# A change to a kernel

A Trainium2 kernel in Tile. Each change is traced through the code before it is run; then its result is given, and at the end why.

## The inputs

From the reference program:

~~~python
D_MODEL = 1024
BATCH = 1
SEQ = 512
DEPTH = 1
CHUNK = 64
QBLOCK = 128
SB_HEADS = 8
SB_HEAD_DIM = 64
SB_WIDTH = SB_HEADS * SB_HEAD_DIM
HG_HEADS = 8
HG_KDIM = 64
HG_VDIM = 64
HG_WIDTH = HG_HEADS * HG_KDIM
HG_VWIDTH = HG_HEADS * HG_VDIM
N_BRANCHES = 2
N_GROUPS = 4
EXPERTS_PER_GROUP = 4
N_EXPERTS = N_GROUPS * EXPERTS_PER_GROUP
TOP_K_INNER = 2
D_EXPERT = 512
IN_COLS = 3 * SB_WIDTH + 2 * HG_WIDTH + 2 * HG_VWIDTH + N_BRANCHES * D_MODEL
EPS = 1e-6
MEM_LEN = 256
RET_HEADS = 8
RET_DK = 64
RET_DV = 64
RET_CHUNK = 128
RET_WIDTH = RET_HEADS * RET_DV
RET_THETA_BASE = 10000.0
DIFF_HEADS = 4
DIFF_DQK = 64
DIFF_DV = 2 * DIFF_DQK
DIFF_WIDTH = DIFF_HEADS * DIFF_DV
Q_BLOCK = 128
MIX_WIDTH = RET_WIDTH + DIFF_WIDTH
RET_QK_COLS = RET_HEADS * RET_DK
DIFF_QK_COLS = DIFF_HEADS * 2 * DIFF_DQK
IN_SIZES = (RET_QK_COLS, RET_QK_COLS, RET_WIDTH, RET_WIDTH, DIFF_QK_COLS, DIFF_QK_COLS, DIFF_WIDTH)
XATTN_HEADS = 4
XATTN_DH = D_MODEL // XATTN_HEADS
def setup_inputs(seed=0):
    out = dict(first_inputs(seed))
    for name, value in second_inputs(seed + 1).items():
        if name != "x":
            out[name + "_2"] = value
    return out
def setup_inputs(seed=0):
    import zlib
    import numpy as np
    out = dict(_drawn_inputs(seed))
    spreads = {}
    factors = {'hg_norm_g': 3.816,
     'b_router_group': 3.286,
     'b_router_expert': 4.951,
     'diff_q_gain_2': 5.593,
     'diff_k_gain_2': 4.491,
     'diff_subln_2': 6.119,
     'group_scale_2': 4.301,
     'norm_x_2': 8.0,
     'norm_mem_2': 8.0,
     'xq_gain_2': 8.0,
     'xk_gain_2': 8.0,
     'norm_ffn_2': 13.956}
    for name, (base, spread) in spreads.items():
        noise = np.random.default_rng([zlib.crc32(name.encode()), seed]).standard_normal(out[name].shape)
        drawn = base * np.exp(spread * noise) if base else spread * noise
        out[name] = __import__('jax').numpy.asarray(drawn.astype(out[name].dtype))
    for name, factor in factors.items():
        out[name] = (out[name] * factor).astype(out[name].dtype)
    return out
~~~

## The kernel

This version passes the check below. Parts that the changes do not touch are left out, as marked.

~~~python
import math
from contextlib import ExitStack
import numpy as np
import concourse.bass as bass
import concourse.tile as tile
from concourse import mybir
F32 = mybir.dt.float32
F32R = mybir.dt.float32r
BF = mybir.dt.bfloat16
U8 = mybir.dt.uint8
I32 = mybir.dt.int32
AF = mybir.ActivationFunctionType
OP = mybir.AluOpType
AX = mybir.AxisListType.X
PSUM = bass.MemoryType.PSUM
DRAM = bass.MemoryType.DRAM
D = 1024
S = 512
NT = 4
EPS = 1e-6
NEG = -1e30
NEXP = 16
HID = 2816
CAP = 96
OVER = 10
NSL = 12
NRX = 8
NRX2 = 12
def shape_constants():
# ... lines 30 to 32 left out
    f32 = np.float32
    c["ident"] = (p == f).astype(f32)
    c["ones64"] = (p // 64 == f // 64).astype(f32)
    c["tri"] = (p >= f).astype(f32)
# ... lines 37 to 44 left out
    c["eid"] = np.broadcast_to(np.arange(16)[None, :], (128, 16)).astype(f32)
    names = ["ident", "ones64", "tri", "strict", "neg_sb", "neg_df", "slot", "tok", "eid", "spare"]
    off, o = {}, 0
    for n in names:
# ... lines 49 to 66 left out
    lev = np.ascontiguousarray(np.concatenate(masks, 1), dtype=f32)
    return {"c_small": small, "c_big": big, "c_mask": lev}, off
CONSTS, OFF = shape_constants()
def bcast_row(ap, n):
    return bass.AP(tensor=ap.tensor, offset=ap.offset, ap=[[0, 128], [1, n]])
def body(tc, a, out):
    nc = tc.nc
    V, A, T, G = nc.vector, nc.scalar, nc.tensor, nc.gpsimd
    es = ExitStack()
    def pool(name, bufs, side=None, space=None, stack=None):
        kw = {}
        if side:
            kw["side"] = side
        if space is not None:
            kw["space"] = space
        return (stack or es).enter_context(tc.tile_pool(name=name, bufs=bufs, **kw))
    def order(later, earlier):
        tc.add_manual_dep(later.ins, earlier.ins.name,
                          mybir.DependencyInfo(mybir.DependencyClass.NoSync, mybir.DependencyReason.DATA),
                          reason="order")
    cp = pool("cp", 1)
    sp = pool("sp", 2)
    wp = pool("wp", 1)
    hp = pool("hp", 1)
    ps = pool("ps", 1, space=PSUM)
    dp = pool("dp", 1, space=DRAM)
    banks = [ExitStack(), None]
    def four_banks(name, pairs=0):
        banks[0].close()
        banks[1] = (pool(name, 1, space=PSUM, stack=banks[0]), 4 - 2 * pairs, pairs)
    four_banks("at0")
    def psum(tag, name="ps"):
        if tag == "at":
            return banks[1][0].tile([128, 512], F32, name=name, tag="at", bufs=banks[1][1])
        return ps.tile([128, 512], F32, name=name, tag=tag, bufs=2)
    def psum2(tag="at2"):
        return banks[1][0].tile([128, 2, 512], F32, name=tag, tag=tag, bufs=banks[1][2])
    def new_hT():
        return (hp.tile([128, 8, S], F32R, name="hTh"), hp.tile([128, 8, S], F32R, name="hTl"))
    x_in = a["x"][0]
    st1 = ExitStack()
    jp = pool("j1", 2, side="right", stack=st1)
    ini = ExitStack()
    ip = pool("ip", 1, side="right", stack=ini)
    csm = ip.tile([128, CONSTS["c_small"].shape[1]], F32, name="csm")
    def gain_row(n):
        g = sp.tile([128, D], F32, name="gain", bufs=1)
        nc.scalar.dma_start(g, bcast_row(a[n], D))
        return g
    xin = [jp.tile([128, D], F32, name="xin", bufs=4) for _ in range(NT)]
    g1 = sp.tile([128, D], F32, name="gain", bufs=1)
    nc.sync.dma_start(xin[0], x_in[0:128, :])
    nc.sync.dma_start(g1, bcast_row(a["ln1_g"], D))
    nc.scalar.dma_start(csm[:, :128], a["c_small"][:, :128])
    raw0 = []
    for t in range(1, NT):
        nc.sync.dma_start(xin[t], x_in[t * 128:(t + 1) * 128, :])
        if t > 1:
            raw0.append(wp.tile([128, 8, 128], F32, name="wraw", tag="wraw", bufs=3))
            c0 = 2048 + (t - 2) * 128
            nc.sync.dma_start(raw0[-1], a["w_in"][0][:, c0:c0 + 128].rearrange("(k p) c -> p k c", p=128))
    nc.sync.dma_start(csm[:, 128:], a["c_small"][:, 128:])
    def cs(n):
        o, w = OFF[n]
        return csm[:, o:o + w]
    epsc = cp.tile([128, 1], F32, name="epsc")
    V.memset(epsc, EPS)
    onec = cp.tile([128, 1], F32, name="onec")
    V.memset(onec, 1.0)
    def ln_exp_tables():
        return tc.keep_in_program_order(A.preload_act_table_set("natural_log_exp_and_others"))
    ln_exp_tables()
    ident = cp.tile([128, 128], F32, name="ident")
    V.tensor_copy(ident, cs("ident"))
    CE = 1024
    def split(src, nk, ncol, raw=None, after=None, new=None, tags=(("whi", 4), ("wlo", 4))):
        if raw is not None:
            w = raw
        else:
            w = new(nk, ncol) if new else wp.tile([128, nk, ncol], F32, name="wraw", tag="wraw", bufs=3)
            nc.sync.dma_start(w, src)
        hi, lo = (wp.tile([128, nk, ncol], F32R, name=t, tag=t, bufs=n) for t, n in tags)
        i1 = A.copy(hi, w)
        i2 = V.tensor_sub(lo, w, hi.bitcast(F32))
        if after:
            order(i1, after[0])
            order(i2, after[1])
        last_split[:] = [i1, i2]
        return hi, lo
    last_split = []
    def load(w2, k0, nk, c0, ncol, after=None, new=None):
        return split(w2[k0 * 128:(k0 + nk) * 128, c0:c0 + ncol].rearrange("(k p) c -> p k c", p=128), nk, ncol,
                     after=after, new=new)
    def parts(x):
        return [q if isinstance(q, list) else [q[:, k, :] for k in range(q.shape[1])] for q in x]
    def mm3(o, lh, ll, rh, rl, first, last):
        T.matmul(o, lh, rh, start=first, stop=False)
        T.matmul(o, lh, rl, start=False, stop=False)
        T.matmul(o, ll, rh, start=False, stop=last)
    def ws(w2, nk, c0, ntile, x, n, evac, lead=0, raws=()):
        xh, xl = parts(x)
        per = CE // (nk * 128)
        got = []
        for j in range(ntile):
            if j % per == 0:
                if j // per < len(raws):
                    got = [split(None, nk, per * 128, raws[j // per])]
                else:
                    got = [load(w2, 0, nk, c0 + j * 128, min(per, ntile - j) * 128)]
            wh, wl = got[0]
            cc = slice((j % per) * 128, (j % per) * 128 + 128)
            if j < lead:
                if j == 0:
                    firsts = []
                o = psum("mm")
                firsts.append((o, wh, wl, cc))
                if j == lead - 1:
                    for hf in range(2):
                        t0, t1 = hf * n // 2, (hf + 1) * n // 2
                        for o, wh, wl, cc in firsts:
                            for k in range(nk):
                                mm3(o[:, t0:t1], wh[:, k, cc], wl[:, k, cc], xh[k][:, t0:t1], xl[k][:, t0:t1],
                                    k == 0, k == nk - 1)
                    for i, f in enumerate(firsts):
                        evac(i, f[0][:, :n])
                continue
            o = psum("mm")
            for k in range(nk):
                mm3(o[:, :n], wh[:, k, cc], wl[:, k, cc], xh[k][:, :n], xl[k][:, :n], k == 0, k == nk - 1)
            evac(j, o[:, :n])
    def ts(w2, nk, c0, ntok, x, evac, by_token=True, tag="mm", after=None, korder=None, new=None):
        xh, xl = parts(x)
        kk = CE // 512
        ks = korder or list(range(0, nk, kk))
        def part(o, w, k0, t):
            wh, wl = w
            for k in range(kk):
                mm3(o, xh[k0 + k][:, t * 128:(t + 1) * 128], xl[k0 + k][:, t * 128:(t + 1) * 128],
                    wh[:, k, :], wl[:, k, :], k0 == ks[0] and k == 0, k0 == ks[-1] and k == kk - 1)
        if by_token:
            ch = [load(w2, k0, kk, c0, 512, after, new) for k0 in ks]
            for t in range(ntok):
                o = psum(tag)
                for k0, w in zip(ks, ch):
                    part(o, w, k0, t)
                evac(t, o)
        else:
            o = [psum(tag[t] if isinstance(tag, list) else tag) for t in range(ntok)]
            for k0 in ks:
                w = load(w2, k0, kk, c0, 512, after, new)
                for t in range(ntok):
                    part(o[t], w, k0, t)
            for t in range(ntok):
                evac(t, o[t])
    def hilo(hi, lo, src):
        A.copy(hi, src)
        last_lo[:] = [V.tensor_sub(lo, src, hi.bitcast(F32))]
    last_lo = []
    def normed(xrow, g, p, pre=None):
        ss = sp.tile([128, 1], F32, name="ss", bufs=4)
        lr = sp.tile([128, 1], F32, name="lnr", bufs=4)
        q = sp.tile([128, 1], F32, name="rstd", bufs=4)
        j = p.tile([128, D], F32, name="hn", bufs=2)
        if pre is None:
            A.activation(j, xrow, AF.Square, accum_out=ss)
        else:
            A.activation(j[:, 512:], xrow[:, 512:], AF.Square, accum_out=ss)
        A.activation(lr, ss, AF.Ln, bias=epsc if pre is None else pre, scale=1.0 / D)
        A.activation(q, lr, AF.Exp, scale=-0.5)
        h = p.tile([128, D], F32, name="hn", bufs=2)
        for c in (0, 512):
            V.scalar_tensor_tensor(h[:, c:c + 512], xrow[:, c:c + 512], q, g[:, c:c + 512], op0=OP.mult, op1=OP.mult)
        return h
    def half_ss(xrow, p):
        ss = sp.tile([128, 1], F32, name="ss", bufs=4)
        j = p.tile([128, 512], F32, name="hj", bufs=1)
        A.activation(j, xrow[:, :512], AF.Square, accum_out=ss)
        pre = sp.tile([128, 1], F32, name="pre", bufs=4)
        V.tensor_scalar(pre, ss, 1.0 / D, EPS, op0=OP.mult, op1=OP.add)
        return pre
    def transposed(h, t, put, tag="tp"):
        for c0 in (0, 4):
            o = psum(tag).rearrange("p (c t) -> p c t", c=4)
            for c in range(4):
                T.transpose(o[:, c, :], h[:, (c0 + c) * 128:(c0 + c + 1) * 128], ident)
            put(c0, t, o)
    def put_hT(hT):
        def f(c0, t, o):
            hilo(hT[0][:, c0:c0 + 4, t * 128:(t + 1) * 128], hT[1][:, c0:c0 + 4, t * 128:(t + 1) * 128], o)
        return f
    def rms_bcast(m, n, p, w=S, rbufs=2, name="rb"):
        q = p.tile([128, S], F32, name=name, bufs=rbufs)[:, :w]
        A.activation(q, m, AF.Ln, bias=epsc, scale=1.0 / n)
        A.activation(q, q, AF.Exp, scale=-0.5)
        return q
    def sums(tag, ones, *sq):
        w = sq[0].shape[1]
        m = psum2()[:, 0, :w] if tag == "at2" else psum(tag)[:, :w]
        for i, q in enumerate(sq):
            T.matmul(m, ones, q, start=(i == 0), stop=(i == len(sq) - 1))
        return m
    hT = new_hT()
    for t in range(NT):
        transposed(normed(xin[t], g1, jp), t, put_hT(hT))
    ones64r = cp.tile([128, 128], F32R, name="ones64r")
    order(V.tensor_copy(ones64r, cs("ones64")), last_lo[0])
    ones64 = ones64r.bitcast(F32)
    eid = cp.tile([128, 16], F32, name="eid")
    order(V.tensor_copy(eid, cs("eid")), last_lo[0])
    spare = cp.tile([128, 1], F32, name="spare")
    order(V.tensor_copy(spare, cs("spare")), last_lo[0])
    rows = ip.tile([128, 128], F32, name="rows")
    G.memset(rows, 0.0)
    RO = {}
    r = 0
    for n, cnt in (("hg_norm_g", 4), ("hg_lb_logits", 8), ("group_scale_2", 8), ("xq_gain_2", 2),
                   ("xk_gain_2", 2), ("diff_subln_2", 1)):
        RO[n] = r
        ap = a[n]
        nc.gpsimd.dma_start(rows[r:r + cnt, :], bass.AP(tensor=ap.tensor, offset=ap.offset, ap=[[128, cnt], [1, 128]]))
        r += cnt
    for n in ("diff_q_gain_2", "diff_k_gain_2"):
        RO[n] = r
        ap = a[n]
        nc.gpsimd.dma_start(rows[r:r + 1, :], bass.AP(tensor=ap.tensor, offset=ap.offset, ap=[[0, 1], [0, 2], [1, 64]]))
        r += 1
    pr = psum("tp")
    T.transpose(pr[:, :128], rows, ident)
    cols = cp.tile([128, 128], F32, name="cols")
    order(V.tensor_copy(cols, pr[:, :128]), last_lo[0])
    def col(n, i=0):
        return cols[:, RO[n] + i:RO[n] + i + 1]
    identb = cp.tile([128, 128], BF, name="identb")
    order(V.tensor_copy(identb, ident), last_lo[0])
    negsb = cp.tile([128, 128], BF, name="negsb")
    order(V.tensor_copy(negsb, cs("neg_sb")), last_lo[0])
    negdf = cp.tile([128, 128], F32, name="negdf")
    order(V.tensor_copy(negdf, cs("neg_df")), last_lo[0])
    strictb = cp.tile([128, 128], BF, name="strictb")
    order(V.tensor_copy(strictb, cs("strict")), last_lo[0])
    slotb = cp.tile([128, 128], BF, name="slotb")
    order(V.tensor_copy(slotb, cs("slot")), last_lo[0])
    tokb = cp.tile([128, NT, 3], BF, name="tokb")
    order(V.tensor_copy(tokb, cs("tok").rearrange("p (b c) -> p b c", c=3)), last_lo[0])
    onesb = cp.tile([128, 128], BF, name="onesb")
    G.memset(onesb, 1.0)
    tri = cp.tile([128, 128], F32R, name="tri")
    order(V.tensor_copy(tri, cs("tri")), last_lo[0])
    onesr = cp.tile([128, 128], F32R, name="onesr")
    order(V.tensor_copy(onesr, onesb), last_lo[0])
    onesf = onesr.bitcast(F32)
    lo_ = RO["hg_lb_logits"]
    l0, l1 = cols[:, lo_:lo_ + 4], cols[:, lo_ + 4:lo_ + 8]
    lbt = cp.tile([128, 5, 4], F32, name="lbt")
# ... lines 321 to 327 left out
    V.tensor_mul(lb, le0, lmx)
    V.tensor_scalar(oml, lb, -1.0, 1.0, op0=OP.mult, op1=OP.add)
    lv = ip.tile([128, 4, 64], F32, name="lv")
    nc.gpsimd.dma_start(lv, bcast_row(a["diff_lambda_2"], 256).rearrange("p (i d) -> p i d", i=4))
    lp = ip.tile([128, 2, 64], F32, name="lp")
    lv2 = lv.rearrange("p (i j) d -> p i j d", j=2)
    order(V.tensor_mul(lp, lv2[:, :, 0, :], lv2[:, :, 1, :]), last_lo[0])
    ls = cp.tile([128, 2], F32, name="ls")
    V.reduce_sum(ls, lp, axis=AX)
    A.activation(ls, ls, AF.Exp)
    lam = cp.tile([128, 1], F32, name="lam")
    V.scalar_tensor_tensor(lam, ls[:, 0:1], 0.2, ls[:, 1:2], op0=OP.add, op1=OP.subtract)
    gdf = cp.tile([128, 4], F32, name="gdf")
    V.tensor_scalar(gdf, cols[:, RO["group_scale_2"] + 4:RO["group_scale_2"] + 8], col("diff_subln_2"), 1.0 - 0.2,
                    op0=OP.mult, op1=OP.mult)
    gq8 = cp.tile([128, 1], F32, name="gq8")
    V.tensor_scalar(gq8, col("diff_q_gain_2"), 0.125, None, op0=OP.mult)
    ini.close()
    st1.close()
    at = ExitStack()
    yp = pool("yp", 1, stack=at)
    yhg = [yp.tile([128, 4, S], F32R, name=f"yhg{i}") for i in range(2)]
    ysb = [yp.tile([128, 4, S], F32R, name=f"ysb{i}") for i in range(2)]
    slp = pool("slp", 1, stack=at)
    mask = yp.tile([128, S], F32, name="mask")
    G.memset(mask[:, 128:], 0.0)
    V.tensor_copy(mask[:, :128], negsb)
    def slot(name):
        return slp.tile([128, S], F32, name=name, tag="sl", bufs=NSL)
    def slots2(name):
        return slp.tile([128, 2, S], F32, name=name, tag="sl2", bufs=4)
# ... lines 359 to 361 left out
    segf = hg.tile([128, S], F32, name="lf", bufs=1)
    nc.scalar.dma_start(segf, a["c_big"][:, 0:S])
    seg = hg.tile([128, S], BF, name="seg")
    V.tensor_copy(seg, segf)
    mk = hg.tile([128, 5, 8, 64], U8, name="mk")
    mf = hg.tile([128, S], F32, name="lf", bufs=1)[:, :320]
# ... lines 368 to 370 left out
    hgt = hg.tile([128, 4, S], F32, name="hgt")
    def ev_f(t, o):
        s = slot("hk")
        hk[t] = s
        A.activation(s, o, AF.Sigmoid)
        V.tensor_scalar(s, s, oml[:, t:t + 1], lb[:, t:t + 1], op0=OP.mult, op1=OP.add)
    def ev_q(t, o):
        hqq[t] = slots2("hq")
        for h in range(2):
            q = hqq[t][:, h, :]
            hq[2 * t + h] = q
            G.memset(q[64 - 64 * h:128 - 64 * h, :], 0.0)
            A.activation(q[64 * h:64 * h + 64, :], o[64 * h:64 * h + 64, :], AF.Silu)
    def ev_g(t, o):
        A.copy(hgt[:, t, :], o)
    def ev_i(t, o):
        hv[t] = slot("hv")
        A.copy(hv[t], o)
    ws(w_in, 8, 2048, 4, hT, S, ev_f, lead=2, raws=raw0)
    ws(w_in, 8, 1536, 4, hT, S, ev_q)
    pre_le = ln_exp_tables()
    for t in range(4):
        lf = hg.tile([128, S], F32, name="lf", bufs=1)
        order(A.activation(lf, hk[t], AF.Ln), pre_le)
        hc[t] = slot("hc")
        V.tensor_tensor_scan(hc[t], seg, lf, 0.0, op0=OP.mult, op1=OP.add)
        V.tensor_scalar(hk[t], hk[t], -1.0, 1.0, op0=OP.mult, op1=OP.add)
    ts(w_in, 8, 2560, 4, hT, ev_i)
    ws(w_in, 8, 3072, 4, hT, S, ev_g)
    order(A.activation(hgt.rearrange("p t s -> p (t s)"), hgt.rearrange("p t s -> p (t s)"), AF.Silu), pre_le)
    ln_exp_tables()
    KT = [hg.tile([128, S], F32, name=f"KT{i}") for i in range(2)]
    QT = [hg.tile([128, 2, 256], F32, name=f"QT{i}") for i in range(2)]
    ST = [hg.tile([128, 3, 128], F32, name=f"ST{i}") for i in range(2)]
    for z in KT + QT + ST:
        G.memset(z, 0.0)
    def halves(ap, m):
        return ap.rearrange("p (g h i) -> p g h i", h=2, i=m)
    def blocks(ap):
        return ap.rearrange("p (b t) -> p b t", b=4)
    turn = [0]
    def hgrn_pair(t):
        std = hg.tile([128, 2, 4, 128], F32, name="std", bufs=2)
        cum, k = hc[t], hk[t]
        tot = [cum[:, b * 128 + 127:b * 128 + 128] for b in range(4)]
        for h in range(2):
            o = blocks(psum("at"))
            for b in range(4):
                T.matmul(o[:, b, :], k[:, b * 128:(b + 1) * 128], hq[2 * t + h][:, b * 128:(b + 1) * 128],
                         start=True, stop=True)
            V.tensor_mul(std[:, h], o, ident[:, None, :].to_broadcast([128, 4, 128]))
        for lev, m in enumerate((1, 2, 4, 8, 16, 32, 64)):
            i = turn[0] % 2
            turn[0] += 1
            K_, Q_ = KT[i], QT[i]
            ng = S // (2 * m)
            cv = halves(cum, m)
            e = hg.tile([128, S], F32, name="e", bufs=2)
            ev = halves(e, m)
            if m > 1:
# ... lines 431 to 434 left out
                V.tensor_mul(halves(K_, m)[:, :, 0, :], halves(k, m)[:, :, 0, :], ev[:, :, 0, :])
            else:
                V.tensor_sub(ev[:, :, 1, :], cv[:, :, 1, :], cv[:, :, 0, :])
                A.activation(ev[:, :, 1, :], ev[:, :, 1, :], AF.Exp)
                V.tensor_copy(halves(K_, m)[:, :, 0, :], halves(k, m)[:, :, 0, :])
            V.tensor_mul(Q_.rearrange("p h (g i) -> p h g i", i=m),
                         hqq[t].rearrange("p h (g two i) -> p h g two i", two=2, i=m)[:, :, :, 1, :],
                         ev[:, None, :, 1, :].to_broadcast([128, 2, ng, m]))
            o = psum("at").rearrange("p (h t) -> p h t", h=2)
            for b in range(4):
                T.matmul(o[:, :, b * 64:(b + 1) * 64], K_[:, b * 128:(b + 1) * 128], Q_[:, :, b * 64:(b + 1) * 64],
                         start=True, stop=True)
            if m <= 8:
                V.copy_predicated(halves(std.rearrange("p h b t -> p (h b t)"), m)[:, :, 1, :],
                                  mk[:, lev].rearrange("p b (g i) -> p (b g) i", i=m),
                                  o.rearrange("p h (g i) -> p (h g) i", i=m))
            else:
                sv = std.rearrange("p h b t -> p (h b) t")
                ob = o.rearrange("p h (b t) -> p (h b) t", b=4)
# ... lines 454 to 458 left out
        e = hg.tile([128, S], F32, name="e", bufs=2)
# ... lines 460 to 463 left out
        dec = hg.tile([128, 2, 1], F32, name="dec", bufs=2)
        A.activation(dec, blocks(cum)[:, 1:3, 127:128], AF.Exp)
        e = hg.tile([128, S], F32, name="e", bufs=2)
        A.activation(e[:, 0:384], cum[:, 128:512], AF.Exp)
        qd = hg.tile([128, 384], F32, name="qd", bufs=1)
        for h in range(2):
            p_ = slice(64 * h, 64 * h + 64)
            V.tensor_mul(qd[p_, :], hq[2 * t + h][p_, 128:512], e[p_, 0:384])
        kp = psum("at")[:, 0:384]
        for b in range(3):
            T.transpose(kp[:, b * 128:(b + 1) * 128], K_[:, b * 128:(b + 1) * 128], ident)
        kt = hg.tile([128, 384], F32, name="kt", bufs=1)
        A.copy(kt, kp)
        kv = blocks(psum("at"))
        for b in range(3):
            T.matmul(kv[:, b, :], kt[:, b * 128:(b + 1) * 128], hv[b][:, t * 128:(t + 1) * 128], start=True, stop=True)
        for b in range(3):
            for h in range(2):
                p_ = slice(64 * h, 64 * h + 64)
                if b == 0:
                    V.tensor_copy(st[p_, 0, p_], kv[p_, 0, p_])
                else:
                    V.scalar_tensor_tensor(st[p_, b, p_], st[p_, b - 1, p_], dec[p_, b - 1, :], kv[p_, b, p_],
                                           op0=OP.mult, op1=OP.add)
        o = psum("tp")
        for b in range(4):
            cc = slice(b * 128, (b + 1) * 128)
# ... lines 491 to 495 left out
        sq = hg.tile([128, S], F32, name="sq", bufs=1)
        A.activation(sq, o, AF.Square)
        rb = rms_bcast(sums("at", ones64, sq), 64, hg, rbufs=1)
        y = hg.tile([128, S], F32, name="sq", bufs=1)
        V.scalar_tensor_tensor(y, o, col("hg_norm_g", t), rb, op0=OP.mult, op1=OP.mult)
        V.tensor_mul(y, y, hgt[:, t, :])
        hilo(yhg[0][:, t, :], yhg[1][:, t, :], y)
# ... lines 503 to 505 left out
    def ev_sq(t0):
        def f(t, o):
            sq_[t0 + t] = slot("sq")
            A.activation(sq_[t0 + t], o, AF.Copy, scale=0.125)
        return f
    def ev_sk(t0):
        def f(t, o):
            sk_[t0 + t] = slot("sk")
            last_sk[:] = [A.copy(sk_[t0 + t], o)]
        return f
    def ev_sv(t, o):
        sv_[t] = slot("sv")
        A.copy(sv_[t], o)
    last_sk = []
    ts(w_in, 8, 1024, 4, hT, ev_sv)
    for t in range(4):
        ws(w_in, 8, t * 128, 1, hT, S, ev_sq(t))
        ws(w_in, 8, 512 + t * 128, 1, hT, S, ev_sk(t))
    hgst.close()
    sbst = ExitStack()
# ... lines 526 to 529 left out
    def sb_pair(t):
        y = psum("tp", name="ysbp")
        z, ph, pl = {}, {}, {}
        for j in (3, 2, 1, 0):
            c0, n = 128 * j, S - 128 * j
            o = psum2("sc")[:, :, :n]
            for h in range(2):
                T.matmul(o[:, h], sk_[t][hs[h], c0:c0 + 128], sq_[t][hs[h], c0:], start=True, stop=True)
            z[j] = sb.tile([128, 2, n], F32, name=f"z{j}", bufs=2 if j > 1 else 1)
            V.tensor_add(z[j], o, mask[:, None, :n].to_broadcast([128, 2, n]))
            ph[j], pl[j] = (sb.tile([128, 2, n], F32R, name=f"p{q}{j}", bufs=2 if j > 1 else 1) for q in "hl")
            e = sb.tile([128, 2, S], F32, name="ea", bufs=2)[:, :, :n]
# ... lines 542 to 545 left out
            hilo(ph[j], pl[j], e)
            o = psum2("run")[:, :, :n]
            for h in range(2):
                for i in range(j, 4):
                    m = tri if i == j else onesr
                    oo = o[:, h, (i - j) * 128:]
                    T.matmul(oo, m, ph[i][:, h], start=(i == j), stop=False)
# ... lines 553 to 564 left out
    def ev_gate(key):
        def f(t, o):
            if key == "s":
                if t % 2 == 0:
                    gtp[0] = slots2("gt")
                gt[key, t] = gtp[0][:, t % 2, :]
            else:
                gt[key, t] = slot("gt")
            order(A.copy(gt[key, t], o), last_sk[0])
        return f
    ws(w_in, 8, 3584, 8, hT, S, ev_gate("s"))
    ws(w_in, 8, 4608, 8, hT, S, ev_gate("h"))
    sbst.close()
    kvst = ExitStack()
    kvp = pool("kvp", 1, side="right", stack=kvst)
    knT = kvp.tile([128, 8, 256], F32, name="knT")
    xst1 = ExitStack()
    xp = pool("xp", 1, side="right", stack=xst1)
    xr = xp.tile([128, NT, D], F32, name="xr")
# ... lines 584 to 589 left out
    def sig(key, t):
        return order(A.activation(gt[key, t], gt[key, t], AF.Sigmoid), last_exp[0])
    def ev_b1(c):
        def f(t, o):
            tm[t] = gp.tile([128, S], F32, name="tm", bufs=3)
            V.tensor_mul(tm[t], o, gt["s", c + t])
        return f
    def ev_b2(c):
        def f(t, o):
            q = gt["h", c + t]
            V.tensor_mul(q, o, q)
            V.tensor_add(tm[t], tm[t], q)
            hilo(mg[0][:, c + t, :], mg[1][:, c + t, :], tm[t])
        return f
# ... lines 604 to 610 left out
    gst.close()
    at.close()
    def residual_product(w2, xT, p, then, tag="at", korder=None):
        pre = {}
        def ev0(t, o):
            V.tensor_add(xr[:, t, :512], xr[:, t, :512], o)
            pre[t] = half_ss(xr[:, t, :], p)
        def ev1(t, o):
            V.tensor_add(xr[:, t, 512:], xr[:, t, 512:], o)
            then(t, pre[t])
        ts(w2, 8, 0, 4, xT, ev0, by_token=False, tag=tag, korder=korder)
        ts(w2, 8, 512, 4, xT, ev1)
    est = ExitStack()
    mtp = pool("mtp", 1, stack=est)
    mT = (mtp.tile([128, 8, 256], F32R, name="mTh"), mtp.tile([128, 8, 256], F32R, name="mTl"))
# ... lines 626 to 628 left out
    for t in range(2):
        q = mn.tile([128, D], F32, name="min", bufs=2)
        nc.scalar.dma_start(q, a["mem_2"][0][t * 128:(t + 1) * 128, :])
        transposed(normed(q, gm_, mn), t, put_hT(mT))
    mnst.close()
    rk = pool("rk", 1, stack=est)
    rxp = pool("rxp", 1, stack=est)
    nx_ = [0]
    def raw_x(nk, ncol):
        i = nx_[0] % (NRX + NRX2 + 3)
        nx_[0] += 1
        if i < NRX:
            return rxp.tile([128, nk, ncol], F32, name="rx", tag="rx", bufs=NRX)
        if i >= NRX + NRX2:
            return wp.tile([128, nk, ncol], F32, name="wraw", tag="wraw", bufs=3)
        return ep.tile([128, nk, ncol], F32, name="rx2", tag="rx2", bufs=NRX2)
# ... lines 645 to 647 left out
    xn_d = dp.tile([S + 128, D], F32, name="xn_d")
    xa_d = dp.tile([S + 128, D], F32, name="xa_d")
    zz = rp.tile([128, D], F32, name="hn", bufs=2)
# ... lines 651 to 653 left out
    wr = rp.tile([128, 8, 20], F32, name="wr")
    nc.scalar.dma_start(wr[:, :, 0:4], a["w_router_group"][0].rearrange("(k p) c -> p k c", p=128))
    nc.scalar.dma_start(wr[:, :, 4:20], a["w_router_expert"][0].rearrange("(k p) c -> p k c", p=128))
    br = rp.tile([20, 1], F32, name="br")
    nc.scalar.dma_start(br[0:4, :], a["b_router_group"].rearrange("o c -> c o"))
    nc.scalar.dma_start(br[4:20, :], a["b_router_expert"].rearrange("o c -> c o"))
    L = rk.tile([128, NT, 20], F32, name="L")
    def route_block(t, pre):
        nc.gpsimd.dma_start(xa_d[t * 128:(t + 1) * 128, :], xr[:, t, :])
        h = normed(xr[:, t, :], g2, rp, pre)
        nc.gpsimd.dma_start(xn_d[t * 128:(t + 1) * 128, :], h)
        tT = rp.tile([128, 8, 128], F32, name="tT", bufs=2)
        def put(c0, t_, o):
            A.copy(tT[:, c0:c0 + 4, :], o)
        transposed(h, t, put)
        pl_ = psum("at")
        for k in range(8):
            T.matmul(pl_[:20, :128], wr[:, k, :], tT[:, k, :], start=(k == 0), stop=(k == 7))
        lgT = rp.tile([20, 128], F32, name="lgT", bufs=2)
        V.tensor_scalar(lgT, pl_[:20, :128], br, None, op0=OP.add)
        pq = psum("at")
        T.transpose(pq[:, :20], lgT, ident[:20, :20])
        V.tensor_copy(L[:, t, :], pq[:, :20])
    residual_product(a["w_out"][0], mg, rp, route_block)
    nt_ = [0]
    def rt(shape):
        nt_[0] += 1
        return rk.tile([128] + shape, F32, name=f"rt{nt_[0]}")
    def place(v):
        c = rt([NT, 4, 4])
        V.tensor_tensor(c, v[:, :, None, :].to_broadcast([128, NT, 4, 4]),
                        v[:, :, :, None].to_broadcast([128, NT, 4, 4]), op=OP.is_gt)
        for j in range(1, 4):
            V.tensor_tensor(c[:, :, j, :j], v[:, :, :j], v[:, :, j:j + 1].to_broadcast([128, NT, j]), op=OP.is_ge)
        r = rt([NT, 4])
        V.reduce_sum(r, c, axis=AX)
        return r
    gl, el = L[:, :, 0:4], L[:, :, 4:20]
    og = rt([NT, 4])
    V.tensor_scalar(og, place(gl), 0.0, None, op0=OP.is_equal)
# ... lines 694 to 698 left out
    def of_group(q, o_):
        V.tensor_mul(q.rearrange("p b (g j) -> p b g j", g=4), og[:, :, :, None].to_broadcast([128, NT, 4, 4]),
                     o_[:, :, None, :].to_broadcast([128, NT, 4, 4]))
    both = rt([NT, 4])
    V.tensor_scalar(both, pl, 1.5, None, op0=OP.is_lt)
    oab = rk.tile([128, NT, 16], BF, name="oab")
    of_group(oab, both)
    pk = psum("at")
    for b in range(NT):
        for c in range(b):
            T.matmul(pk[:, b * 16:(b + 1) * 16], onesb, oab[:, c, :], start=(c == 0), stop=False)
        T.matmul(pk[:, b * 16:(b + 1) * 16], strictb, oab[:, b, :], start=(b == 0), stop=True)
    rank = pk[:, :64].rearrange("p (b e) -> p b e", b=NT)
    mrank = rt([NT, 16])
    V.scalar_tensor_tensor(mrank, rank, 1.0, oab, op0=OP.add, op1=OP.mult)
    V.tensor_scalar(mrank, mrank, -1.0, None, op0=OP.add)
    gm = rt([NT])
    V.reduce_max(gm, gl, axis=AX)
# ... lines 717 to 720 left out
    V.reduce_sum(wgrp, gd, axis=AX)
# ... lines 722 to 724 left out
        V.tensor_scalar(o_, pl, float(i), None, op0=OP.is_equal)
# ... lines 726 to 730 left out
        V.reduce_sum(mm_[i], m_, axis=AX)
# ... lines 732 to 735 left out
    V.tensor_scalar(den, dd, 1.0, None, op0=OP.add)
# ... lines 737 to 744 left out
    tw = rk.tile([128, NT, 16, 6], BF, name="tw")
# ... lines 746 to 751 left out
    idx = rk.tile([CAP, NEXP], I32, name="idx")
    wsl = rk.tile([CAP, NEXP], F32, name="wsl")
    def slots_of(pi, n, ix, w):
        pis = rk.tile([CAP, n, 6], F32, name="pis", bufs=2)
        V.tensor_copy(pis, pi)
        q = rk.tile([CAP, n], F32, name="piq", bufs=2)
        V.tensor_scalar(q, pis[:, :, 2], -1.0, 1.0, op0=OP.mult, op1=OP.add)
        V.scalar_tensor_tensor(q, q, spare[:CAP, :], pis[:, :, 0], op0=OP.mult, op1=OP.add)
        V.scalar_tensor_tensor(ix, pis[:, :, 1], 128.0, q, op0=OP.mult, op1=OP.add)
        V.tensor_add(q, pis[:, :, 3], pis[:, :, 4])
        V.tensor_add(w, q, pis[:, :, 5])
    def find_slots(e0, ne=4):
        pi = psum("tp")[:CAP, :6 * ne].rearrange("p (e c) -> p e c", c=6)
        for e in range(ne):
            for b in range(NT):
                eq = rk.tile([128, CAP], BF, name="eqs", bufs=8)
                V.tensor_scalar(eq, slotb[:, :CAP], mrank[:, b, e0 + e:e0 + e + 1], None, op0=OP.is_equal)
                T.matmul(pi[:, e, :], eq, tw[:, b, e0 + e, :], start=(b == 0), stop=(b == NT - 1))
        slots_of(pi, ne, idx[:, e0:e0 + ne], wsl[:, e0:e0 + ne])
    find_slots(0, 2)
    find_slots(2, 2)
    pc = psum("at")
    for b in range(NT):
        T.matmul(pc[:, :16], onesb, oab[:, b, :], start=(b == 0), stop=(b == NT - 1))
# ... lines 776 to 779 left out
    V.tensor_scalar(nov, cnt, float(CAP), None, op0=OP.is_gt)
    for lim in range(2 * CAP, S, CAP):
        V.tensor_scalar(tmp, cnt, float(lim), None, op0=OP.is_gt)
        V.tensor_add(nov, nov, tmp)
    ovi = rt([16])
    V.tensor_tensor_scan(ovi, onesf[:, :16], nov, 0.0, op0=OP.mult, op1=OP.add)
    ovb = rt([16])
    V.tensor_sub(ovb, ovi, nov)
    nov_i = rk.tile([128, 1], I32, name="nov_i")
# ... lines 789 to 792 left out
    def ev_k(t, o):
        A.copy(knT[:, t, :], o)
        q = rk.tile([128, 256], F32, name="ksq", bufs=3)
        A.activation(q, o, AF.Square)
        kraw[t] = q
        if t % 2:
            rb = rk.tile([128, 256], F32, name="krb", bufs=2)
            A.activation(rb, sums("tp", onesf, kraw[t - 1], q), AF.Ln, bias=epsc, scale=1.0 / 256)
            A.activation(rb, rb, AF.Exp, scale=-0.5)
            for i in range(2):
                kn = knT[:, t - 1 + i, :]
                V.scalar_tensor_tensor(kn, kn, col("xk_gain_2", i), rb, op0=OP.mult, op1=OP.mult)
    def ev_v(c0):
        def f(t, o):
            A.copy(mv[:, t, c0:c0 + 512], o)
        return f
    ws(a["xkv_2"][0], 8, 0, 8, mT, 256, ev_k)
    ep_st = ExitStack()
    ep = pool("ep", 1, side="right", stack=ep_st)
    XG = hp.tile([128, 4, D], F32, name="XG", tag="hTh")
    XT = hp.tile([128, 4, 8, CAP], F32R, name="XT", tag="hTl")
    def fetch(ix, i):
        G.indirect_dma_start(out=XG[:CAP, i, :], out_offset=None, in_=xn_d[:, :],
                             in_offset=bass.IndirectOffsetOnAxis(ap=ix, axis=0))
    def prep(j, i):
        xg = XG[:CAP, j, :]
        for c0 in (0, 4):
            o = psum("at")[:, :4 * CAP].rearrange("p (c t) -> p c t", c=4)
            for c in range(4):
                T.transpose(o[:, c, :], xg[:, (c0 + c) * 128:(c0 + c + 1) * 128], ident[:CAP, :CAP])
            hilo(XT[:, 2 * i, c0:c0 + 4, :], XT[:, 2 * i + 1, c0:c0 + 4, :], o)
    def expert(wsrc, ix, wcol, i, then=None):
        yo = XG[:CAP, 2 + i, :]
# ... lines 826 to 828 left out
        for wn in ("w_exp_gate", "w_exp_up"):
            o = psum("mm")[:CAP, :]
            for k0 in range(0, 8, 2):
                wh, wl = wsrc(wn, k0, 2)
                for k in range(2):
                    mm3(o, xh[:, k0 + k, :], xl[:, k0 + k, :], wh[:, k, :], wl[:, k, :], k0 + k == 0, k0 + k == 7)
            gu.append(o)
            if not gu[1:]:
                if then:
                    then()
                step("down")
        act = ep.tile([CAP, 512], F32, name="act", bufs=1)
        last_silu[:] = [A.activation(act, gu[0], AF.Silu)]
        V.tensor_mul(act, act, gu[1])
        ah = ep.tile([128, 4, CAP], F32R, name="ah", bufs=1)
        al = ep.tile([128, 4, CAP], F32R, name="al", bufs=1)
        def turn():
            o = psum("tp")[:, :4 * CAP].rearrange("p (c t) -> p c t", c=4)
            for c in range(4):
                T.transpose(o[:, c, :], act[:, c * 128:(c + 1) * 128], ident[:CAP, :CAP])
            hilo(ah, al, o)
        def down():
            oo = [psum("at")[:CAP, :] for _ in range(2)]
            for k in range(4):
                wh, wl = wsrc("w_exp_down", k, 1)
                for c in range(2):
                    mm3(oo[c], ah[:, k, :], al[:, k, :], wh[:, 0, c * 512:(c + 1) * 512],
                        wl[:, 0, c * 512:(c + 1) * 512], k == 0, k == 3)
            for c in range(2):
                A.activation(yo[:, c * 512:(c + 1) * 512], oo[c], AF.Copy, scale=wcol)
            G.indirect_dma_start(out=xa_d[:, :], out_offset=bass.IndirectOffsetOnAxis(ap=ix, axis=0),
                                 in_=yo, in_offset=None, compute_op=OP.add)
        pending.update(turn=turn, down=down)
    def step(n):
        f = pending.pop(n, None)
        if f:
            f()
    def finish():
        step("turn")
        step("down")
    pending = {}
    last_silu = []
    def static_w(e):
        def f(wn, k0, n):
            if (e, wn, k0) in ready:
                return ready.pop((e, wn, k0))
            return split(None, n, 1024 // n, ahead.pop((e, wn, k0), None) or raw_w(e, wn, k0, n))
        return f
    def raw_w(e, wn, k0, n):
        w = raw_x(n, 1024 // n)
        nc.sync.dma_start(w, a[wn][0, e, k0 * 128:(k0 + n) * 128, :].rearrange("(k p) c -> p k c", p=128))
        return w
    ahead, ready = {}, {}
    def load_ahead(e):
        seq = [(e, wn, k0, 2) for wn in ("w_exp_gate", "w_exp_up") for k0 in range(0, 8, 2)]
        seq += [(e + 1, "w_exp_gate", k0, 2) for k0 in range(0, 8, 2)]
        seq += [(e, "w_exp_down", k0, 1) for k0 in range(4)]
        for e_, wn, k0, n in seq[:NRX + NRX2]:
            ahead[e_, wn, k0] = raw_w(e_, wn, k0, n)
        for e_, wn, k0, n in seq[:3]:
            ready[e_, wn, k0] = split(None, n, 1024 // n, ahead.pop((e_, wn, k0)))
    def further_blocks():
        with tc.If(nb > 0):
            it = rk.tile([128, 1], F32, name="it")
            V.memset(it, 0.0)
            with tc.For_i(0, nb, 1):
                sel = rk.tile([128, 16], F32, name="sel")
                s2 = rk.tile([128, 16], F32, name="s2")
# ... lines 897 to 899 left out
                q3 = rk.tile([128, 3], F32, name="q3")
# ... lines 901 to 904 left out
                V.tensor_sub(q3[:, 1:2], it, q3[:, 1:2])
                V.tensor_scalar(q3[:, 1:2], q3[:, 1:2], float(CAP), float(CAP), op0=OP.mult, op1=OP.add)
                ms = rk.tile([128, NT, 16], F32, name="ms")
                V.tensor_mul(ms, mrank, sel[:, None, :].to_broadcast([128, NT, 16]))
                mb = rk.tile([128, NT], F32, name="mb")
                V.reduce_sum(mb, ms, axis=AX)
                V.tensor_scalar(mb, mb, q3[:, 1:2], None, op0=OP.subtract)
                two = rk.tile([128, NT, 6], F32, name="two")
# ... lines 913 to 915 left out
                twb = rk.tile([128, NT, 6], BF, name="twb")
                V.tensor_copy(twb, two)
                pi = psum("tp")[:CAP, :6]
                for b in range(NT):
                    eq = rk.tile([128, CAP], BF, name="eqs", bufs=8)
                    V.tensor_scalar(eq, slotb[:, :CAP], mb[:, b:b + 1], None, op0=OP.is_equal)
                    T.matmul(pi, eq, twb[:, b, :], start=(b == 0), stop=(b == NT - 1))
                ixo = rk.tile([CAP, 1], I32, name="ixo")
                wso = rk.tile([CAP, 1], F32, name="wso")
                slots_of(pi.rearrange("p (o c) -> p o c", o=1), 1, ixo, wso)
                ei = rk.tile([128, 1], I32, name="ei")
                V.tensor_copy(ei, q3[:, 0:1])
                er = nc.values_load(ei[0:1, 0:1], min_val=0, max_val=NEXP - 1)
                def dyn_w(wn, k0, n):
                    return split(a[wn][0, bass.ds(er, 1), k0 * 128:(k0 + n) * 128, :].rearrange(
                        "o (k p) c -> p (o k) c", p=128), n, 1024 // n, tags=(("wraw", 3), ("wraw", 3)))
                fetch(ixo, 0)
# ... lines 933 to 945 left out
        def then(e=e):
            if e + 1 < NEXP:
                prep((e + 1) % 2, (e + 1) % 2)
            if e + 2 < NEXP:
                fetch(idx[:, e + 2:e + 3], e % 2)
# ... lines 951 to 954 left out
    ep_st.close()
    order(ln_exp_tables(), last_silu[0])
    mvp = pool("mvp", 1, side="right", stack=kvst)
    mv = mvp.tile([128, 2, D], F32, name="mv")
    aft = list(last_split)
    for c0 in (0, 512):
        ts(a["xkv_2"][0], 8, 1024 + c0, 2, mT, ev_v(c0), by_token=False, tag="tp" if c0 else "mm", after=aft,
           new=lambda nk, ncol: rxp.tile([128, nk, ncol], F32, name="rx", tag="rx", bufs=NRX))
# ... lines 963 to 965 left out
    gn = cb.tile([128, D], F32, name="gain2", bufs=1)
    nc.scalar.dma_start(gn, bcast_row(a["norm_mix_2"], D))
    x2_d = dp.tile([S, D], F32, name="x2_d")
    hT = new_hT()
    for t in range(NT):
        xv = cb.tile([128, D], F32, name="xv", bufs=4)
        nc.gpsimd.dma_start(xv, xa_d[t * 128:(t + 1) * 128, :])
        x2 = normed(xv, gf, cb)
        nc.gpsimd.dma_start(x2_d[t * 128:(t + 1) * 128, :], x2)
        transposed(normed(x2, gn, cb), t, put_hT(hT))
    cst.close()
    est.close()
# ... lines 978 to 980 left out
    def slot2(name, dt=F32):
        return mp.tile([128, S], dt, name=name, tag="s2", bufs=15)
    tst = ExitStack()
    tb = pool("tb", 1, side="right", stack=tst)
    def tmp_(name, bufs):
        return tb.tile([128, S], F32, name=name, tag=name, bufs=bufs)
    four_banks("at1", 2)
    def pair_(name, bufs):
        return tb.tile([128, 2, S], F32, name=name, tag=name, bufs=bufs)
    w2 = a["w_in_2"][0]
    dqn, dkn, dvn = {}, {}, {}
    def sq_sums(tag, ones, o, name):
        q = tmp_(name, 1)
        A.activation(q, o, AF.Square)
        hl = [tb.tile([128, S], F32R, name=name + n, bufs=2 if name == "sq" else 1) for n in "hl"]
        hilo(*hl, q)
        return sums(tag, ones, *hl)
    def qk_norm(o):
        raw = tmp_("raw", 4)
        V.tensor_copy(raw, o)
        return raw, rms_bcast(sq_sums("tp", ones64r, o, "sq"), 64, tb)
    def ev_dq(c):
        def f(t, o):
            raw, rb = qk_norm(o)
            dqn[c + t] = slot2("dq")
            V.scalar_tensor_tensor(dqn[c + t], raw, gq8, rb, op0=OP.mult, op1=OP.mult)
        return f
    def ev_dk(c):
        def f(t, o):
            raw, rb = qk_norm(o)
            dkn[c + t] = slot2("dk")
            V.scalar_tensor_tensor(dkn[c + t], raw, col("diff_k_gain_2"), rb, op0=OP.mult, op1=OP.mult)
        return f
    def ev_dv(t, o):
        dvn[t] = slot2("dv")
        A.copy(dvn[t], o)
    def diff_head(h):
        oT = psum("tp")
        for i in range(4):
            n = 128 * (i + 1)
            o = psum2()
            for m in range(2):
                ms = slice(64 * m, 64 * m + 64)
                T.matmul(o[:, m, :n], dqn[h][ms, i * 128:(i + 1) * 128], dkn[h][ms, :n], start=True, stop=True)
            V.tensor_add(o[:, :, n - 128:n], o[:, :, n - 128:n], negdf[:, None, :].to_broadcast([128, 2, 128]))
            st = sp.tile([128, 2, 3], F32, name="dmx", bufs=4)
            V.reduce_max(st[:, :, 0], o[:, :, :n], axis=AX)
            V.tensor_scalar(st[:, :, 0], st[:, :, 0], -1.0, None, op0=OP.mult)
            pp = pair_("pp", 3)[:, :, :n]
            for m in range(2):
                A.activation(pp[:, m], o[:, m, :n], AF.Exp, bias=st[:, m, 0:1], accum_out=st[:, m, 1:2])
            V.reciprocal(st[:, :, 2], st[:, :, 1])
            V.tensor_scalar(pp[:, 1], pp[:, 1], st[:, 1, 2:3], lam, op0=OP.mult, op1=OP.mult)
            V.scalar_tensor_tensor(pp[:, 0], pp[:, 0], st[:, 0, 2:3], pp[:, 1], op0=OP.mult, op1=OP.subtract)
            pt = o[:, 0, :n]
            for j in range(i + 1):
                T.transpose(pt[:, j * 128:(j + 1) * 128], pp[:, 0, j * 128:(j + 1) * 128], ident)
            aT = tmp_("aT", 2)[:, :n]
            A.copy(aT, pt)
# ... lines 1040 to 1043 left out
        y = tmp_("hsq", 1)
        V.scalar_tensor_tensor(y, oT, gdf[:, h:h + 1], rb, op0=OP.mult, op1=OP.mult)
        for i in range(2):
            mx[i][4 + h] = mp.tile([128, S], F32R, name="mxd", tag="mxd", bufs=8)
        hilo(mx[0][4 + h], mx[1][4 + h], y)
    ts(w2, 8, 3072, 4, hT, ev_dv)
    for c in (0, 2):
        ws(w2, 8, 2048 + c * 128, 2, hT, S, ev_dq(c))
        ws(w2, 8, 2560 + c * 128, 2, hT, S, ev_dk(c))
        for h in (c, c + 1):
            diff_head(h)
    tabs = tb.tile([128, 3, S], F32, name="tabs")
# ... lines 1056 to 1059 left out
    def ev_rv(t, o):
        rv[t] = slot2("rv")
        A.copy(rv[t], o)
    def ev_rg(t, o):
        rg[t] = slot2("rg")
        A.copy(rg[t], o)
    def rotated(o, scale):
        raw = tmp_("raw", 4)
        A.activation(raw, o, AF.Copy, scale=scale)
        sw = tmp_("sw", 2)
        for g in range(4):
            src = g ^ 1
            nc.scalar.dma_start(sw[g * 32:(g + 1) * 32, :], raw[src * 32:(src + 1) * 32, :])
        V.tensor_mul(raw, raw, ct)
        V.tensor_mul(sw, sw, st_)
        return raw, sw
    def ev_rq(c):
        def f(t, o):
            raw, sw = rotated(o, 1.0)
            rq[c + t] = slot2("rq")
            V.tensor_add(rq[c + t], raw, sw)
        return f
    def ev_rk(c):
        def f(t, o):
            raw, sw = rotated(o, 0.125)
            rk_[c + t] = slot2("rk")
            V.tensor_add(rk_[c + t], raw, sw)
        return f
# ... lines 1088 to 1125 left out
    xr = xp.tile([128, NT, D], F32, name="xr2")
    for t in range(NT):
        nc.gpsimd.dma_start(xr[:, t, :], x2_d[t * 128:(t + 1) * 128, :])
    def normed_product(w, xT, gname, korder=None):
        g = gain_row(gname)
        st = ExitStack()
        p = pool("nx", 1, side="right", stack=st)
        hT_ = new_hT()
        def then(t, pre):
            transposed(normed(xr[:, t, :], g, p, pre), t, put_hT(hT_))
        residual_product(w, xT, p, then, ["mm", "mm", "tp", "tp"], korder)
        st.close()
        return hT_
    hT = normed_product(a["w_out_2"][0], mx, "norm_x_2", [4, 6, 0, 2])
# ... lines 1140 to 1142 left out
    oT = (xa.tile([128, 8, S], F32R, name="xoh"), xa.tile([128, 8, S], F32R, name="xol"))
    qn = {}
    vh, vl = (xa.tile([128, 2, D], F32R, name=n) for n in ("vh", "vl"))
    def xtile(name, bufs, dt=F32):
        return xa.tile([128, S], dt, name=name, bufs=bufs)
    def ev_xq(t, o):
        raw = xtile("xqn", 4)
# ... lines 1150 to 1161 left out
    def x_head(h):
        pts = [psum("at") for _ in range(2)]
        for i2 in range(2):
# ... lines 1165 to 1169 left out
            mx_ = sp.tile([128, 2], F32, name="xmx", bufs=3)
            V.reduce_max(mx_, o, axis=AX)
            V.tensor_scalar(mx_, mx_, -1.0 / 16, None, op0=OP.mult)
            sm = sp.tile([128, 2], F32, name="xsm", bufs=3)
            p = xa.tile([128, 2, 256], F32, name="xp_", bufs=2)
# ... lines 1175 to 1196 left out
    hT = normed_product(a["xo_2"][0], oT, "norm_ffn_2")
# ... lines 1198 to 1200 left out
    NH = HID // 128
    aT = (fp.tile([128, NH, S], F32R, name="aTh"), fp.tile([128, NH, S], F32R, name="aTl"))
    sg = {}
    def ev_fg(t, o):
        sg[t] = fp.tile([128, S], F32, name="fsg", bufs=1)
        A.activation(sg[t], o, AF.Silu)
    def ev_fu(c):
        def f(t, o):
            V.tensor_mul(sg[t], sg[t], o)
            hilo(aT[0][:, c + t, :], aT[1][:, c + t, :], sg[t])
        return f
    for c in range(0, NH):
# ... lines 1213 to 1215 left out
        elif c > 1:
            ws(a["w_gate_2"][0], 8, c * 128, 1, hT, S, ev_fg)
            ws(a["w_up_2"][0], 8, c * 128, 1, hT, S, ev_fu(c))
    def ev_out(c0):
        def f(t, o):
            V.tensor_add(xr[:, t, c0:c0 + 512], xr[:, t, c0:c0 + 512], o)
            nc.scalar.dma_start(out[0, t * 128:(t + 1) * 128, c0:c0 + 512], xr[:, t, c0:c0 + 512])
        return f
# ... lines 1224 to 1230 left out
_CONST_NAMES = list(CONSTS)
def build(inputs):
    import concourse.bacc as bacc
    nc = bacc.Bacc("TRN2", target_bir_lowering=False, num_devices=1)
    arrays, args = {}, {}
    for name, arr in list(inputs.items()) + list(CONSTS.items()):
        arr = np.ascontiguousarray(arr)
        arrays[f"in_{name}_dram"] = arr
        args[name] = nc.dram_tensor(f"in_{name}_dram", arr.shape, mybir.dt.from_np(arr.dtype),
                                    kind="ExternalInput").ap()
    out = nc.dram_tensor("out_0_dram", (1, S, D), F32, kind="ExternalOutput").ap()
    with tile.TileContext(nc) as tc:
        body(tc, args, out)
    return nc, arrays
def kernel(**inputs):
    from concourse.bass_utils import run_bass_kernel_spmd
    nc, arrays = build(inputs)
    r = run_bass_kernel_spmd(nc, [arrays], core_ids=[0])
    return r.results[0]["out_0_dram"]
~~~

## The check

Each version is built for the chip and then run in the instruction-level simulator with its race detector on. The run must end, and the outputs must be finite and agree with the reference within bounds. A version can fail by a data race, a semaphore race, a deadlock, NaN or inf, wrong values, a read of memory that it has not written, or a refusal by the build. The simulator fills memory that was never written with NaN and refuses most reads of bytes that still belong to an earlier tile. Tile gives a tile its slot at its first write; tiles of one tag take their slots in the order in which the code first writes them, while other ready work may be reordered; a deadlock over slots is found when the kernel is built.

## Change 1, to the kernel above

~~~diff
--- before.py
+++ after.py
@@ -114,9 +114,9 @@
         nc.scalar.dma_start(g, bcast_row(a[n], D))
         return g
     xin = [jp.tile([128, D], F32, name="xin", bufs=4) for _ in range(NT)]
-    g1 = sp.tile([128, D], F32, name="gain", bufs=1)
+    g1r = ip.tile([1, D], F32, name="g1r")
     nc.sync.dma_start(xin[0], x_in[0:128, :])
-    nc.sync.dma_start(g1, bcast_row(a["ln1_g"], D))
+    nc.scalar.dma_start(g1r, a["ln1_g"])
     nc.scalar.dma_start(csm[:, :128], a["c_small"][:, :128])
     raw0 = []
     for t in range(1, NT):
@@ -125,7 +125,6 @@
             raw0.append(wp.tile([128, 8, 128], F32, name="wraw", tag="wraw", bufs=3))
             c0 = 2048 + (t - 2) * 128
             nc.sync.dma_start(raw0[-1], a["w_in"][0][:, c0:c0 + 128].rearrange("(k p) c -> p k c", p=128))
-    nc.sync.dma_start(csm[:, 128:], a["c_small"][:, 128:])
     def cs(n):
         o, w = OFF[n]
         return csm[:, o:o + w]
@@ -170,7 +169,7 @@
         for j in range(ntile):
             if j % per == 0:
                 if j // per < len(raws):
-                    got = [split(None, nk, per * 128, raws[j // per])]
+                    got = [raws[j // per]]
                 else:
                     got = [load(w2, 0, nk, c0 + j * 128, min(per, ntile - j) * 128)]
             wh, wl = got[0]
@@ -244,11 +243,13 @@
         pre = sp.tile([128, 1], F32, name="pre", bufs=4)
         V.tensor_scalar(pre, ss, 1.0 / D, EPS, op0=OP.mult, op1=OP.add)
         return pre
-    def transposed(h, t, put, tag="tp"):
+    def transposed(h, t, put, tag="tp", seen=None):
         for c0 in (0, 4):
             o = psum(tag).rearrange("p (c t) -> p c t", c=4)
             for c in range(4):
-                T.transpose(o[:, c, :], h[:, (c0 + c) * 128:(c0 + c + 1) * 128], ident)
+                i = T.transpose(o[:, c, :], h[:, (c0 + c) * 128:(c0 + c + 1) * 128], ident)
+            if seen is not None:
+                seen[:] = [i]
             put(c0, t, o)
     def put_hT(hT):
         def f(c0, t, o):
@@ -266,8 +267,30 @@
             T.matmul(m, ones, q, start=(i == 0), stop=(i == len(sq) - 1))
         return m
     hT = new_hT()
+    wz = ip.tile([128, S], BF, name="wz")
+    V.memset(wz, 0.0)
+    wo = psum("mm")
+    one = ip.tile([1, 128], F32, name="one")
+    V.memset(one, 1.0)
+    g1 = psum2().rearrange("p i c -> p (i c)")
+    for i in range(2):
+        T.matmul(g1[:, i * 512:(i + 1) * 512], one, g1r[:, i * 512:(i + 1) * 512], start=True, stop=True)
+    last_t = []
+    def keep_busy(n):
+        for _ in range(n):
+            i = T.matmul(wo, wz[:, :128], wz, start=True, stop=True)
+            if last_t:
+                order(i, last_t[0])
+    keep_busy(14)
+    early = []
     for t in range(NT):
-        transposed(normed(xin[t], g1, jp), t, put_hT(hT))
+        transposed(normed(xin[t], g1, jp), t, put_hT(hT), seen=last_t)
+        if t < 2:
+            keep_busy((7, 0)[t])
+        if t == 1:
+            early = [split(None, 8, 128, raw) for raw in raw0]
+    raw0 = early
+    nc.scalar.dma_start(csm[:, 128:], a["c_small"][:, 128:])
     ones64r = cp.tile([128, 128], F32R, name="ones64r")
     order(V.tensor_copy(ones64r, cs("ones64")), last_lo[0])
     ones64 = ones64r.bitcast(F32)
~~~

### Trace

1. The diff, hunk by hunk.
 - Hunk 1: the `gain` tile `g1` of [128, 1024] F32 in `sp` goes. `g1r` [1, 1024] F32 in `ip` is loaded on the scalar queue.
 - Hunk 2: the sync-queue load of `csm[:, 128:]` goes.
 - Hunk 3: in `ws`, a `raws` entry is now taken as a ready (hi, lo) pair.
 - Hunk 4: `transposed` gains `seen`, which records the last transpose.
 - Hunk 5: `wz` [128, 512] BF and `one` [1, 128] F32 go in `ip`. `wo` is a PSUM tile of tag `mm`. `g1` is now a PSUM tile from `psum2()`, tag `at2`, filled by two matmuls. `keep_busy` adds 14 + 7 + 0 matmuls, the splits of `raw0` move up, and `csm[:, 128:]` is loaded on scalar after the loop.

2. The source row: `nc.scalar.dma_start(g1r, a["ln1_g"])`. Do shapes agree? The old code read 1024 contiguous elements from the offset. With DEPTH = 1 and the other parameters indexed `[0]`, a shape of (1, 1024) fits [1, 1024]. Both matmuls read `g1r` on partition 0, which this DMA writes in full (4096 bytes). The read depends on the DMA, so Tile puts a wait there.

3. The broadcast product: `T.matmul(g1[:, i*512:(i+1)*512], one, g1r[:, i*512:(i+1)*512], start=True, stop=True)`. lhsT is [1, 128], rhs [1, 512], the output [128, 512]: K = 1, M = 128, N = 512. For i = 0 the bytes are 0 to 2047 of the pair, for i = 1 they are 2048 to 4095, so each output fills exactly one 2 KiB bank. Each starts its own bank's group. `one` is memset to 1.0 first. The value is 1.0 times the gain, and the operands are legal on TensorE.

4. Who reads `g1`? `normed` uses `g[:, c:c+512]` as in1 of `V.scalar_tensor_tensor`, with `xrow` and `q` in SBUF. The Trainium skill's PSUM page allows VectorE one tensor input from PSUM; here there is exactly one, and the output is in SBUF. This is legal.

5. Where does the `at2` tile get its space? `psum2` is `banks[1][0].tile([128, 2, 512], F32, name=tag, tag=tag, bufs=banks[1][2])`. The last printed call before this point is `four_banks("at0")`, with `pairs=0`, so `banks[1] = (pool, 4 - 2*0, 0)`. Hence `bufs=banks[1][2]` is 0: the tag `at2` is asked for with zero slots. Nothing in the hunks changes `four_banks("at0")`, and nothing printed between it and the new `psum2()` calls `four_banks` again.

6. Could 0 be read as "use the pool's default", which is 1? Then the PSUM is summed. `ps` holds `mm` with 2 slots and `tp` with 2 slots, one bank each: 4 banks. The pool `at0` holds `at` with `bufs=banks[1][1]` = 4: 4 banks, used by `hgrn_pair` through `psum("at")`. That is 8 banks, 16 KiB per partition, all there is by the skill's PSUM page. A slot of `at2` is 2 * 512 * 4 = 4096 bytes, 2 banks. The sum is 10 banks, 20480 bytes against 16384.

7. Might `at0` be closed before `at` is first used, so that the tags never share the pool? `hgrn_pair` uses `psum("at")` and its neighbours. Lines 359 to 361 are left out and could in principle hold such a call; they also have to define `hgst`, `hg` and `w_in`. The zero slot count of step 5 stands in any case, as the write of `g1` comes before those lines. With a real count of zero, the first matmul into `g1` has no slot to take.

8. `keep_busy`: `T.matmul(wo, wz[:, :128], wz, start=True, stop=True)`. lhsT is [128, 128] BF, rhs [128, 512] BF, output one bank. All 21 write zeros into one `mm` slot on one engine, and no one reads it. `wz` is memset in full first. Trips: 14 before the loop with `last_t` empty, 7 after t = 0 ordered after that block's last transpose, and none for t = 1; t = 2 and t = 3 do not call it. The order edges point to earlier instructions, so no cycle arises. `mm` has 2 slots, and `wo` frees after its last matmul, before `ws` with `lead=2` needs both.

9. `early`: at t = 1 the two raw tiles become two `whi`/`wlo` pairs, of 4 slots each. `ws` has per = 1024 // (8*128) = 1. At j = 0, `got = [raws[0]]` unpacks to `wh, wl`; at j = 1 it takes `raws[1]`; at j = 2 and 3 `load` takes the third and fourth slots. No slot waits on an unwritten tile.

10. `csm[:, 128:]` is now loaded after the loop. Its first printed reader is `cs("ones64")`, after the new DMA. `ident` comes from columns 0 to 127, which have their own earlier load. Both are written before read.

11. SBUF space: `ip` grows by 4096 + 1024 + 512 bytes, plus padding, in the opening phase, when few pools are live. `gain` keeps its slot in `sp` for later `gain_row` calls. The full total cannot be formed, and the growth is small.

12. Weighing. The data flow of the row, the warm-up products, the early splits and the moved load all hold. The fault is the slot count of `at2`: zero in the pool that is live. Read literally there is no slot for `g1`; read as the default of 1, the pools need 10 banks of 8. Either reading is met while the kernel is built, before any value is computed. A zero-slot tag could instead surface as a slot deadlock in scheduling, which is less likely than a refusal for space or for the count. The forecast is a refusal by the build.

Verdict before the run: the build refuses it (chance of passing: 9 in 100).

### Result

The version deadlocked.

~~~text
DeadlockException: Deadlock detected!
Tile at2_111 (needed by I-112, InstMatmult from kernel.py::277) is waiting for a slot of tag 'at2' (without tag= or offset=, a tile's tag is its name) of pool 'at0'.
Tile gain_3368 (needed by I-3369, InstDMACopy from kernel.py::114) is waiting for a slot of tag 'gain' (without tag= or offset=, a tile's tag is its name) of pool 'sp' (bufs=1); all of that tag's slots are held by gain_3304.
Tile whi_501 (needed by I-503, InstTensorCopy from kernel.py::148) is waiting for a slot of tag 'whi' (without tag= or offset=, a tile's tag is its name) of pool 'wp' (bufs=4); all of that tag's slots are held by whi_183, whi_187, whi_433, whi_467.
Tile wraw_607 (needed by I-608, InstDMACopy from kernel.py::146) is waiting for a slot of tag 'wraw' (without tag= or offset=, a tile's tag is its name) of pool 'wp' (bufs=3); all of that tag's slots are held by wraw_499, wraw_535, wraw_571.
If the tiles on a line above must be live at the same time, raise bufs= for their tag or give some of them another tag.
  line 1270, in kernel: nc, arrays = build(inputs)
  line 1265, in build: with tile.TileContext(nc) as tc:
~~~

## Trying a fix

Step 5 found it: `at2_111`, needed by I-112, is the `psum2()` tile in pool `at0`, whose `at2` count is 0; the `gain`, `whi` and `wraw` waits likely follow. The two one-bank halves of `g1` need real slots; `at` has four, so no pool changes.

~~~diff
--- before.py
+++ after.py
@@ -235,5 +235,6 @@
         h = p.tile([128, D], F32, name="hn", bufs=2)
         for c in (0, 512):
-            V.scalar_tensor_tensor(h[:, c:c + 512], xrow[:, c:c + 512], q, g[:, c:c + 512], op0=OP.mult, op1=OP.mult)
+            gc = g[c // 512] if isinstance(g, list) else g[:, c:c + 512]
+            V.scalar_tensor_tensor(h[:, c:c + 512], xrow[:, c:c + 512], q, gc, op0=OP.mult, op1=OP.mult)
         return h
     def half_ss(xrow, p):
@@ -273,7 +274,7 @@
     one = ip.tile([1, 128], F32, name="one")
     V.memset(one, 1.0)
-    g1 = psum2().rearrange("p i c -> p (i c)")
+    g1 = [psum("at", name="g1p") for _ in range(2)]
     for i in range(2):
-        T.matmul(g1[:, i * 512:(i + 1) * 512], one, g1r[:, i * 512:(i + 1) * 512], start=True, stop=True)
+        T.matmul(g1[i], one, g1r[:, i * 512:(i + 1) * 512], start=True, stop=True)
     last_t = []
     def keep_busy(n):
~~~

Both halves of `g1` now take two of the four `at` slots, and they are released after the fourth `normed` call, so `hgrn_pair` gets all four back. PSUM stays at 8 banks. Other callers of `normed` still pass a tile and take the old slice. What remains is a fault the deadlock hid: the early splits, or values through the fp32 product. None shows in the printed lines, so a pass is likely. Chance of passing: 86 in 100.

The patched version passed the check.

The run confirms that real slots for `g1` end the deadlock, and the patched version, not run on a chip, passes. The patch cures the fault and keeps every part of the change. While `normed` still reads `g1`, only two of the four `at` slots are free for `hgrn_pair`. Since the two `g1` edits and the one in `normed` ran together, no run tests either alone. No other printed call shows the same slip for certain.

## Why change 1 failed

A tile takes its slot at its first write, here the first `T.matmul` into `g1`, and a tag with zero slots has no release that could ever supply one. The rule comes from the stated slot behaviour and from the message, whose line for this tile names no holder, unlike the other three. Before the change `g1` was an SBUF tile of `sp` with `bufs=1`, filled by DMA, so it asked nothing of the PSUM pools.

On a chip. The build stops while the instructions are being ordered, so no program exists and nothing reaches a chip.

The trace in hindsight. Step 5 found the cause: "the tag `at2` is asked for with zero slots". The forecast went wrong in step 12, which called a slot deadlock "less likely than a refusal for space or for the count". It assumed, without support, that the builder checks a count of zero or replaces it by 1. The stated rules give a slot at the first write and a deadlock over slots at build; step 7 itself had written that the matmul "has no slot to take".

The kernel before the change already calls `four_banks("at0")`, which leaves `psum2` a `bufs` of 0. `sums` calls `psum2` only for the tag `at2`; of the printed calls that run, the first are in `sb_pair`, after the left-out lines 526 to 529, so the printed code does not show which pool serves them.

The 10-bank sum of step 6 follows only from the default-of-1 reading, which the result does not bear out. The warm-up, early splits and moved `csm` load of steps 8 to 10 stand unchanged in the patched version, so none was a fault under this check.

To carry over. When a change takes a tile from a helper whose `bufs` depends on the pool now open, evaluate that count at the new call site. A count of zero leaves the first write waiting for ever, which shows as a slot deadlock during the build.
